# A change to a kernel

A Trainium2 kernel in Tile. Each change is traced through the code before it is run; then its result is given, and at the end why.

## The inputs

From the reference program:

~~~python
D_MODEL = 1024
BATCH = 1
SEQ = 256
DEPTH = 1
GRID_W = 64
CTX_LEN = 256
D_MIX = D_MODEL
N_MIXERS = 4
W_GROUP = D_MIX // N_MIXERS
N_SUB = 4
D_SUB = W_GROUP // N_SUB
OFF_A_X = 0
OFF_A_G = W_GROUP
OFF_B = 2 * W_GROUP
OFF_C = 3 * W_GROUP
OFF_D = 4 * W_GROUP
D_IN = 6 * W_GROUP
RG_CONV = 4
RG_C = 8.0
POOL_WINDOWS = (2, 4, 8, 16)
CONF_KERNEL = 31
N_EXPERTS = 32
TOP_K = 4
D_FF = D_MODEL
SWIGLU_LIMIT = 7.0
SWIGLU_ALPHA = 1.702
MOE_BLOCK = 256
EPS = 1e-6
kernel_name = "hybrid_rglru_pool_fourier_conformer_moe_dit"
_first_inputs = setup_inputs
_narrow_inputs = setup_inputs
~~~

## The kernel

This version passes the check below. Parts that the changes do not touch are left out, as marked.

~~~python
import numpy as np
import concourse.bass as bass
import concourse.tile as tile
from concourse import mybir
F32 = mybir.dt.float32
BF16 = mybir.dt.bfloat16
I32 = mybir.dt.int32
AF = mybir.ActivationFunctionType
ALU = mybir.AluOpType
ENG = mybir.EngineType
PSUM = bass.MemoryType.PSUM
P = 128
D = 1024
L = 256
KT = D // P
NE = 32
TOPK = 4
EPS = 1e-6
CAP = 64
MORE = 32
SLOT = 2048
NSLOT = 18
NCH = 12
W_OUT = [12, 14, 10, 11]
MODS = [0, 1, 2, 3, 9]
RING = [1, 2, 3, 9, 13, 15, 0, 8, 4, 6, 5, 7, 10, 14, 11, 12, 17, 16]
SHIFT = 4096.0
WINDOWS = (2, 4, 8, 16)
NTAP = 31
_VEC = {}
_n = 0
for _name, _w in (("c", 8), ("cc", 8), ("n1", 8), ("b_in", 12), ("caw", 16), ("cab", 4), ("br", 4), ("bi", 4),
                  ("lam", 4), ("bp", 2), ("ps", 2), ("bf", 2), ("cdw", 62), ("cdb", 2), ("lg", 2), ("lb", 2),
                  ("bpw", 2), ("brt", 32), ("n2", 8), ("bo", 8), ("invw", 2), ("edge", 32)):
    _VEC[_name] = (_n, _n + _w)
    _n += _w
NVEC = _n
M0 = NSLOT * SLOT
O_ID, O_IOTA, O_POSM, O_GATE, O_VEC = M0, M0 + 128, M0 + 384, M0 + 448, M0 + 512
O_FGB, O_G2B, O_H = M0 + 768, M0 + 1792, M0 + 2304
O_XE, O_XET, O_P, O_PG, O_S = M0 + 4352, M0 + 4864, M0 + 5376, M0 + 5888, M0 + 6144
O_GH, O_TH, O_UP, O_AT, O_O = M0 + 6656, M0 + 7168, M0 + 7680, M0 + 8192, M0 + 8704
O_VP, O_VPG, O_VS, O_VO, O_VXT = M0 + 9728, M0 + 9856, M0 + 10112, M0 + 10368, M0 + 11392
O_O2 = M0 + 11904
O_G2D = M0 + 12928
O_CL, O_SL, O_CS, O_ONE, O_BD, O_RC = M0 + 768, M0 + 1280, M0 + 1792, M0 + 2048, M0 + 2176, M0 + 3712
O_U32 = M0 + 4224
O_WPW, O_WRT, O_BM, O_SC = M0 + 4352, M0 + 4864, M0 + 5120, M0 + 7680
O_XA, O_GA, O_XB, O_XC = M0 + 7936, M0 + 8978, M0 + 9490, M0 + 10034
O_V, O_VT, O_ACC, O_TAP, O_PT = M0 + 10546, M0 + 11118, M0 + 11630, M0 + 12142, M0 + 12654
O_LB, O_ACC2 = M0 + 13744, M0 + 13808
O_SM = M0 + 14192
WORDS = M0 + 14448
O_XN, O_POS, O_MATS = M0 + 7936, M0 + 12032, M0 + 13312
O_BR, O_BP = M0 + 2176, M0 + 768
O_RT = M0 + 10546
def tile_hybrid_moe(tc, x, ctx, vec, mats, const, pos_col, pos_row, rows, bias, w_mod, w_in, w_out,
                    w_gu, w_down, out):
    nc = tc.nc
    pe, dve, act, pool, sp = nc.tensor, nc.vector, nc.scalar, nc.gpsimd, nc.sync
    with tc.tile_pool(name="big", bufs=1) as big, tc.tile_pool(name="acc", bufs=1, space=PSUM) as acc_pool, \
            tc.manual_schedule():
        B = big.tile([P, WORDS], F32, name="B")
        T = big.tile([96, 3072], BF16, name="T")
        E3 = big.tile([96, NE], BF16, name="E3")
        UB = big.tile([P, P], BF16, name="UB")
        OB = big.tile([P, P], BF16, name="OB")
        MB = big.tile([P, 2, NE], BF16, name="MB")
        CNT = big.tile([1, NE + 1], I32, name="CNT")
        bank = [acc_pool.tile([P, 512], F32, name=f"bank{i}") for i in range(8)]
        def R(off, n):
            return B[:, off:off + n]
        def slot(i):
            return R(i * SLOT, SLOT)
        ident = R(O_ID, 128)
        VEC = R(O_VEC, NVEC)
        def v(name, i=0, n=1):
            a, _ = _VEC[name]
            return VEC[:, a + i:a + i + n]
        half = lambda b, t: bank[b][:, 256 * t:256 * t + 256]
        cols2 = [slice(512 * q, 512 * q + 512) for q in range(2)]
        X = slot(17).rearrange("p (c d) -> p c d", c=2)
        CTX = slot(16).rearrange("p (c d) -> p c d", c=2)
        XT = slot(16).rearrange("p (k n) -> p k n", k=KT)
        YT = slot(17).rearrange("p (k n) -> p k n", k=KT)
        UT = R(14 * SLOT, 4096).rearrange("p (k n) -> p k n", k=KT)
        W_1 = R(8 * SLOT, 8 * 768).rearrange("p (k n) -> p k n", k=KT)
        W_2 = R(11 * SLOT, 8 * 768).rearrange("p (k n) -> p k n", k=KT)
        BMR = R(O_BM, 2048)
        BMA = BMR[:, 0:512].rearrange("p (h n) -> p h n", h=2)
        MB_, MC_, RWN = (BMR[:, 512 * i:512 * i + 512] for i in range(1, 4))
        pos1, pos2 = R(O_POS, 512), R(O_POS + 512, 512)
        rsel = R(O_POS + 1024, 384).rearrange("p (b n) -> p b n", b=3)
        SC = R(O_SC, 256).rearrange("p (k m) -> p k m", k=KT)
        SM = R(O_SM, 256)
        epsc, onec = SM[:, 0:1], SM[:, 3:4]
        MATS = R(O_MATS, 768)
        BD = R(O_BD, 1536).rearrange("p (i n) -> p i n", i=12)
        ONE = R(O_ONE, 128)
        CS = R(O_CS, 256).rearrange("p (b n) -> p b n", b=2)
        CL = R(O_CL, 512).rearrange("p (c n) -> p c n", c=2)
        SL = R(O_SL, 512).rearrange("p (c n) -> p c n", c=2)
        U32 = R(O_U32, 128)
        WPW = R(O_WPW, 512).rearrange("p (k n) -> p k n", k=2)
        WRT = R(O_WRT, 256).rearrange("p (k n) -> p k n", k=KT)
        BR = R(O_BR, 768)
        BP = R(O_BP, 1152).bitcast(BF16).rearrange("p (j n) -> p j n", j=3)
        G1c, GBc, A2c, SH2c = SM[:, 44:52], SM[:, 52:60], SM[:, 200:208], SM[:, 8:16]
        dve.memset(pos1[64:128, :], 0.0)
        dve.memset(pos2, 0.0)
        dve.memset(SC, 0.0)
        pool.memset(epsc, EPS)
        pool.memset(onec, 1.0)
        pool.memset(rsel, 0.0)
        for c in range(2):
            for h in range(2):
                r0 = 64 * c + 32 * h
                pool.memset(rsel[r0:r0 + 1, c, 64 * h:64 * h + 64], 1.0)
        pool.memset(BMR, 0.0)
        def load_mod(i):
            if i < KT:
                h, q = divmod(i, 4)
                for kl in range(2):
                    r0 = (2 * q + kl) * P
                    sp.dma_start(slot(i)[:, 1024 * kl:1024 * kl + 1024].rearrange("p (t n) -> p t n", t=2),
                                 w_mod[r0:r0 + P, 0:2048].rearrange("p (t h n) -> p t h n", t=2, h=2)[:, :, h, :])
            else:
                b, k = divmod(i, KT)
                sp.dma_start(slot(MODS[(i - KT) % 5]), w_mod[k * P:(k + 1) * P, b * 2048:(b + 1) * 2048])
        def load_in1(k):
            sp.dma_start(W_1[:, k, 0:256], w_in[k * P:(k + 1) * P, 0:256])
            sp.dma_start(W_1[:, k, 256:768], w_in[k * P:(k + 1) * P, 1024:1536])
        def load_in2(k):
            sp.dma_start(W_2[:, k, :], w_in[k * P:(k + 1) * P, 256:1024])
        sp.dma_start(ident, const[:, 0:128])
        sp.dma_start(VEC, vec)
        sp.dma_start(pos1[0:64, :], pos_col)
        for g in range(4):
            sp.dma_start(pos2[32 * g:32 * g + 1, :], pos_row[g:g + 1, :])
        sp.dma_start(BR, bias)
        sp.dma_start(CTX, ctx.rearrange("(c p) d -> p c d", p=P))
        sp.dma_start(X, x.rearrange("(c p) d -> p c d", p=P))
        for i in range(4):
            load_mod(i)
        for g in range(4):
            pool.dma_start(BMR[32 * g:32 * g + 1, :], rows[g:g + 1, :])
            pool.dma_start(BMR[32 * g + 1:32 * g + 2, 0:512], rows[g:g + 1, 0:512])
        for k in range(4):
            load_in1(k)
        sp.dma_start(U32, const[:, 128:256])
        for i in range(4, 8):
            load_mod(i)
        for k in range(4, 8):
            load_in1(k)
        t16 = SM[:, 16:32]
        sp_a, sp_b, sp_c, sp_d = (SM[:, 176 + 4 * i:180 + 4 * i] for i in range(4))
        act.activation(t16, v("c", 0, 16), AF.Tanh, scale=0.5)
        act.activation(sp_a, v("lam", 0, 4), AF.Abs)
# ... lines 159 to 165 left out
        def rsqrt_newton(y, w, t):
            act.activation(y, w, AF.Sqrt)
            dve.reciprocal(y, y)
            dve.tensor_tensor(out=t, in0=y, in1=y, op=ALU.mult)
            dve.tensor_tensor(out=t, in0=t, in1=w, op=ALU.mult)
            dve.tensor_scalar(t, t, -0.5, 1.5, op0=ALU.mult, op1=ALU.add)
            dve.tensor_tensor(out=y, in0=y, in1=t, op=ALU.mult)
# ... lines 173 to 176 left out
        XNS = [R(O_XN + 1024 * i, 1024) for i in range(4)]
        pair = lambda t, s: t[:, 2 * s:2 * s + 2]
        def norm1_sq(s, src):
            for c in range(2):
                act.activation(XNS[2 * s + c], src[:, c, :], AF.Square, accum_out=ss[:, 2 * s + c:2 * s + c + 1])
        def norm1(s, src):
            dve.tensor_scalar(pair(ss, s), pair(ss, s), 1.0 / D, EPS, op0=ALU.mult, op1=ALU.add)
            rsqrt_newton(pair(rs, s), pair(ss, s), pair(tn, s))
            act.activation(XNS[2 * s + 1], src[:, 1, :], AF.Copy, scale=rs[:, 2 * s + 1:2 * s + 2])
            dve.tensor_scalar(XNS[2 * s], src[:, 0, :], rs[:, 2 * s:2 * s + 1], None, op0=ALU.mult)
        def transposes(s, k2):
            ps = bank[3 + k2]
            for dk in range(2):
                k = 2 * k2 + dk
                for c in range(2):
                    pe.transpose(ps[:, dk * 256 + c * P:dk * 256 + (c + 1) * P],
                                 XNS[2 * s + c][:, k * P:(k + 1) * P], ident)
        def turned(s, k2, eng):
            dst, src = UT[:, 2 * k2:2 * k2 + 2, (1 - s) * 256:(2 - s) * 256], bank[3 + k2].rearrange("p (k n) -> p k n", k=2)
            if eng is act:
                act.activation(dst, src, AF.Copy)
            else:
                dve.tensor_copy(dst, src)
        def turned_x(k):
            dve.tensor_scalar(UT[:, k, 256:512], half(3 + k // 2, k % 2), A1c[:, k:k + 1], S1c[:, k:k + 1],
                              op0=ALU.mult, op1=ALU.add)
        def raw(k2):
            ps = bank[4 + k2 % 2]
            for dk in range(2):
                k = 2 * k2 + dk
                for c in range(2):
                    pe.transpose(ps[:, dk * 256 + c * P:dk * 256 + (c + 1) * P], X[:, c, k * P:(k + 1) * P], ident)
        def raw_keep(k2):
            ps = bank[4 + k2 % 2]
            act.activation(XT[:, 2 * k2:2 * k2 + 2, :], ps.rearrange("p (k n) -> p k n", k=2), AF.Copy)
# ... lines 212 to 215 left out
        def gemv_a(i):
            w = slot(i)
            for kl in range(2):
                k = 2 * (i % 4) + kl
                for g in range(4):
                    pe.matmul(bank[7][32 * g:32 * g + 32, 0:256], SC[:, k, :], w[:, kl * 1024 + g * 256:kl * 1024 + g * 256 + 256],
                              start=(k == 0), stop=(k == KT - 1))
        def mod_rows(h):
            dve.tensor_tensor(out=BMA[:, h, :], in0=bank[7][:, 0:256], in1=BMA[:, h, :], op=ALU.add)
        def mod_turn(h, tb):
            for j in range(2):
                pe.transpose(tb[:, j * P:(j + 1) * P], BMA[:, h, j * P:(j + 1) * P], ident)
        def mod_cols(h, tb):
            tc_ = tb[:, 0:256].rearrange("p (j g s) -> p j g s", j=2, g=4)
            for s in range(2):
                dve.scalar_tensor_tensor(A1v[:, s, h], tc_[:, :, 2:4, s], 1.0, N1v[:, h], op0=ALU.add, op1=ALU.mult)
                dve.tensor_copy(S1v[:, s, h], tc_[:, :, 0:2, s])
        def modulate(k, s, eng):
            dst = UT[:, k, (1 - s) * 256:(2 - s) * 256]
            a, b = A1c[:, 8 * s + k:8 * s + k + 1], S1c[:, 8 * s + k:8 * s + k + 1]
            if eng is act:
                act.activation(dst, dst, AF.Identity, scale=a, bias=b)
            else:
                eng.tensor_scalar(dst, dst, a, b, op0=ALU.mult, op1=ALU.add)
        def gemv(i):
            b, k = divmod(i, KT)
            w = slot(MODS[(i - KT) % 5])
            for g in range(4):
                pe.matmul(bank[7][32 * g:32 * g + 32, :], SC[:, k, :], w[:, g * 512:(g + 1) * 512],
                          start=(k == 0), stop=(k == KT - 1))
            if i + 5 < 24:
                load_mod(i + 5)
        def load_out(q):
            sp.dma_start(slot(W_OUT[q]).rearrange("p (k n) -> p k n", k=2),
                         w_out[256 * q:256 * q + 256, :].rearrange("(k p) n -> p k n", p=P))
        def w_out_k(k):
            return slot(W_OUT[k // 2])[:, (k % 2) * 1024:(k % 2) * 1024 + 1024]
# ... lines 253 to 307 left out
        XA_, DD = (0, 1), (8, 9, 10, 11)
        where = {0: (0, None), 1: (1, None), 8: (2, 0), 9: (2, 1), 10: (3, 0), 11: (3, 1),
                 6: (5, 0), 7: (5, 1), 2: (6, 0), 3: (6, 1), 4: (4, 0), 5: (4, 1)}
        def proj(n, k):
            b, t = where[n]
            if n in (0, 1):
                w = W_1[:, k, n * P:(n + 1) * P]
            elif n >= 8:
                w = W_1[:, k, (n - 6) * P:(n - 5) * P]
            else:
                w = W_2[:, k, (n - 2) * P:(n - 1) * P]
            if t is None:
                pe.matmul(bank[b], w, UT[:, k, :], start=(k == 0), stop=(k == KT - 1))
            else:
                pe.matmul(half(b, t), w, UT[:, k, 256:512], start=(k == 0 and t == 0), stop=(k == KT - 1 and t == 1))
        def tiles(ns, ks):
            for k in ks:
                for n in ns:
                    proj(n, k)
# ... lines 327 to 370 left out
        MV = MATS.rearrange("p (i n) -> p i n", i=12)
        for h in range(2):
            dve.tensor_copy(BD[64 * h:64 * h + 64, :, 64 * h:64 * h + 64], MV[64 * h:64 * h + 64, :, :])
        XA = R(O_XA, 1042).rearrange("p (t n) -> p t n", t=2)
# ... lines 375 to 377 left out
        V = R(O_V, 572).rearrange("p (t n) -> p t n", t=2)
        XB = R(O_XB, 544).rearrange("p (t n) -> p t n", t=2)
# ... lines 380 to 386 left out
        def bin_(n):
            return v("b_in", n, 1)
        def xa_view(t):
            return XA[:, t, 3:521].rearrange("p (s l) -> p s l", s=2)[:, :, 0:256]
        def two(ap):
            return ap.rearrange("p (s l) -> p s l", s=2)
        VT = R(O_VT, 512).rearrange("p (t n) -> p t n", t=2)
# ... lines 394 to 410 left out
        def lru_gates(i):
            d, t = order[i]
            n = 2 * d + t
            for q in range(2):
                pe.matmul(bank[2 * (i % 2) + q], BD[:, 4 * q + n, :], sets[i][0], start=True, stop=True)
        def lru_tanh(i):
            d, t = order[i]
            n = 2 * d + t
            for q in range(2):
                act.activation(sets[i][1 + q], bank[2 * (i % 2) + q], AF.Tanh, scale=0.5, bias=brh[:, 4 * q + n:4 * q + n + 1])
            act.activation(sets[i][3], sets[i][1], AF.Tanh, scale=sp2[:, n:n + 1], bias=sp2[:, n:n + 1])
            act.activation(sets[i][1], sets[i][1], AF.Exp, scale=sp4n[:, n:n + 1], bias=sp4n[:, n:n + 1])
        def lru_mid(i):
            xc, r, ig, a = sets[i]
            dve.scalar_tensor_tensor(a, r, 1.0, a, op0=ALU.add, op1=ALU.mult)
            dve.scalar_tensor_tensor(ig, ig, 1.0, xc, op0=ALU.add, op1=ALU.mult)
            dve.scalar_tensor_tensor(r, a, -2.0, a, op0=ALU.add, op1=ALU.mult)
            act.activation(a, a, AF.Copy, scale=-1.0, bias=1.0)
        def lru_sqrt(i):
            act.activation(sets[i][1], sets[i][1], AF.Sqrt, scale=-0.25)
        def lru_scan(i):
            xc, r, ig, a = sets[i]
            d, _ = order[i]
            dve.tensor_tensor(out=ig, in0=r, in1=ig, op=ALU.mult)
            if d == 0:
                dve.tensor_tensor_scan(xc, a, ig, 0.0, op0=ALU.mult, op1=ALU.add)
            else:
                dve.tensor_tensor_scan(xc[:, ::-1], a[:, ::-1], ig[:, ::-1], 0.0, op0=ALU.mult, op1=ALU.add)
        ACC = R(O_ACC, 512).rearrange("p (t n) -> p t n", t=2)
        ACC2, ACC3 = R(O_ACC2, 256), R(8 * SLOT + 1536, 256)
        sums = {(0, 0): ACC[:, 0, :], (1, 0): ACC[:, 1, :], (0, 1): ACC3, (1, 1): ACC2}
        turns = [(t, j) for j2 in range(0, NTAP, 2) for j in (j2, j2 + 1) if j < NTAP for t in range(2)]
        done = [0]
        def taps(n):
            while done[0] < min(n, len(turns)):
                t, j = turns[done[0]]
                done[0] += 1
                src, dst, w = V[:, t, j:j + 256], sums[t, j % 2], wdh[:, 2 * j + t:2 * j + t + 1]
                if j == 0:
                    dve.tensor_scalar(dst, src, w, v("cdb", t), op0=ALU.mult, op1=ALU.add)
                elif j == 1:
                    dve.tensor_scalar(dst, src, w, None, op0=ALU.mult)
                else:
                    dve.scalar_tensor_tensor(dst, src, w, dst, op0=ALU.mult, op1=ALU.add)
        def taps_sum():
            for t in range(2):
                dve.tensor_tensor(out=sums[t, 0], in0=sums[t, 0], in1=sums[t, 1], op=ALU.add)
        GA, XC = R(O_GA, 512), R(O_XC, 512)
        Z = R(8 * SLOT, 1024).rearrange("p (c t n) -> p c t n", c=2, t=2)
        GU = R(8 * SLOT + 1024, 512)
        RC = R(O_RC, 512).rearrange("p (t n) -> p t n", t=2)
        VC, SQ, SI = R(O_VT, 512), R(O_XC, 512), R(O_TAP, 512)
        hlf = lambda ap, t: ap[:, 256 * t:256 * t + 256]
        def out_mm(k, first=False):
            for i in range(KT):
                pe.matmul(half(i // 2, i % 2), w_out_k(k)[:, i * P:(i + 1) * P], YT[:, k, :],
                          start=(first and i % 2 == 0), stop=False)
        wt, dn, by_halves = {}, {}, {}
        nxt = [0]
        stream = [(e, k) for e in range(NE - 2) for k in range(NCH)]
        stream += [(e, k) for ks in (range(KT), range(KT, NCH)) for e in (NE - 2, NE - 1) for k in ks]
        def load_chunk(i, e, k, halves=False):
            by_halves[e] = halves
            s = slot(RING[i % NSLOT])
            j = k - KT
            if k < KT:
                sp.dma_start(s, w_gu[e, k * P:(k + 1) * P, :])
                wt[e, k] = s
            elif halves:
                q, h = divmod(j, 2)
                n = 2 if j == 3 else 1
                for b in range(n):
                    kb = 4 // n
                    r0 = 512 * h + kb * P * b
                    sp.dma_start(s[:, 512 * kb * b:512 * kb * (b + 1)].rearrange("p (k n) -> p k n", k=kb),
                                 w_down[e, r0:r0 + kb * P, 512 * q:512 * q + 512].rearrange("(k p) n -> p k n", p=P))
                for b in range(4):
                    dn[e, 4 * h + b, q] = s[:, 512 * b:512 * b + 512]
            else:
                sp.dma_start(s, w_down[e, 256 * j:256 * j + 256, :].rearrange("(p k) n -> p (k n)", k=2))
                for b in range(4):
                    dn[e, 2 * j + b // 2, b % 2] = s[:, 512 * b:512 * b + 512]
        def load_to(n):
            while nxt[0] < min(n, NE * NCH):
                e, k = stream[nxt[0]]
                load_chunk(nxt[0], e, k, e == NE - 1)
                nxt[0] += 1
        ln_b = (5, 4)
        def ln_mean(t):
            pe.matmul(half(ln_b[t], 0), ONE, ACC[:, t, :], start=True, stop=True)
            dve.tensor_tensor(out=hlf(VC, t), in0=ACC[:, t, :], in1=half(ln_b[t], 0), op=ALU.subtract)
            act.activation(hlf(SQ, t), hlf(VC, t), AF.Square)
        def ln_var(t):
            pe.matmul(half(ln_b[t], 0), ONE, hlf(SQ, t), start=True, stop=True)
            act.activation(hlf(SQ, t), half(ln_b[t], 0), AF.Sqrt, bias=epsc)
        def ln_scale(t):
            dve.tensor_tensor(out=hlf(VC, t), in0=hlf(VC, t), in1=hlf(SQ, t), op=ALU.mult)
            dve.tensor_scalar(hlf(VC, t), hlf(VC, t), lgh[:, t:t + 1], lgh[:, 2 + t:3 + t], op0=ALU.mult, op1=ALU.add)
        def gemvs(*ks):
            for i in ks:
                gemv(i)
        tiles(XA_, (4, 5, 6, 7))
        dve.tensor_scalar(xa_view(0), two(bank[0]), bin_(0), None, op0=ALU.add)
        act.activation(xa_view(1), two(bank[1]), AF.Identity, bias=bin_(1))
# ... lines 515 to 569 left out
        PT = R(O_PT, 1088).rearrange("p (b n) -> p b n", b=4)
        edge = v("edge", 0, 32).rearrange("p (t b n) -> p t b n", t=2, b=2)
        for t in range(2):
# ... lines 573 to 580 left out
            for p0, s in ((0, s2), (64, s4)):
                rows_ = slice(p0, p0 + 64)
                ends = s[rows_, 8:264].rearrange("p (b n) -> p b n", b=32)[:, 0::31, :]
                pool.tensor_tensor(out=ends, in0=ends, in1=edge[rows_, t], op=ALU.mult)
        ln_mean(0)
        ln_mean(1)
        gemvs(21, 22)
        load_to(3)
        lru_mid(2)
        lru_mid(3)
        tiles((2, 3), range(4))
# ... lines 592 to 622 left out
        jg = lambda ap: ap.rearrange("p (g j) -> p j g", g=2)
        dve.tensor_copy(jg(G1c), tm[:, :, 0:2, 0])
        dve.tensor_copy(jg(SH2c), tm[:, :, 2:4, 0])
        dve.tensor_tensor(out=GBc, in0=G1c, in1=v("bo", 0, 8), op=ALU.mult)
# ... lines 627 to 653 left out
        LB = R(O_LB, 32)
        for k in range(KT):
            w = WRT[:, k, :]
            if k == 0:
                dve.tensor_scalar(LB, w, SH2c[:, 0:1], None, op0=ALU.mult)
            else:
                dve.scalar_tensor_tensor(LB, w, SH2c[:, k:k + 1], LB, op0=ALU.mult, op1=ALU.add)
        tm = bank[7].rearrange("p (j g m) -> p j g m", j=4, g=4)
        dve.scalar_tensor_tensor(jg(A2c), tm[:, :, 0:2, 0], 1.0, jg(v("n2", 0, 8)), op0=ALU.add, op1=ALU.mult)
        dve.tensor_tensor(out=WRT, in0=WRT, in1=A2c.unsqueeze(2).to_broadcast([P, KT, NE]), op=ALU.mult)
        out_mm(7)
        pe.matmul(bank[6][:, 0:32], onec.to_broadcast([P, P]), LB, start=True, stop=True)
        dve.tensor_tensor(out=LB, in0=bank[6][:, 0:32], in1=v("brt", 0, 32), op=ALU.add)
        load_to(13)
        ssq, rs2, tn2 = SM[:, 240:246].rearrange("p (b c) -> p b c", b=3), SM[:, 246:248], SM[:, 60:62]
        H = R(O_H, 2048).rearrange("p (c d) -> p c d", c=2)
        N = [[bank[4 + 2 * c + q] for q in range(2)] for c in range(2)]
        Y = [[bank[2], bank[3]], [bank[6], bank[7]]]
        rt = R(O_RT, 572)
        LT = rt[:, 0:256]
        LG = rt[:, 256:320].rearrange("p (c e) -> p c e", c=2)
        M8 = rt[:, 320:336].rearrange("p (c e) -> p c e", c=2)
        MK = rt[:, 336:400].rearrange("p (c e) -> p c e", c=2)
        EX = rt[:, 400:464].rearrange("p (c e) -> p c e", c=2)
        nm, sm, rsm = rt[:, 464:466], rt[:, 466:468], rt[:, 468:470]
        jk = R(O_ACC, 512)
        GT = R(O_GATE, 64).rearrange("p (c e) -> p c e", c=2)
        PM = R(O_POSM, 64).rearrange("p (c e) -> p c e", c=2)
        LR = bank[1][:, 0:64].rearrange("p (c e) -> p c e", c=2)
        CN = bank[1][:, 128:160]
        pos = bank[1][:, 256:320].rearrange("p (c e) -> p c e", c=2)
        def finish(b):
            for i in (2 * b, 2 * b + 1):
                for k in range(2):
                    pe.matmul(half(b, i % 2), w_out_k(k)[:, i * P:(i + 1) * P], YT[:, k, :],
                              start=False, stop=(k == 1 and i % 2 == 1))
            for i in (2 * b, 2 * b + 1):
                dve.scalar_tensor_tensor(XT[:, i, :], half(b, i % 2), G1c[:, i:i + 1], XT[:, i, :],
                                         op0=ALU.mult, op1=ALU.add)
        def natural(i):
            for c in range(2):
                pe.transpose(N[c][i // 4][:, (i % 4) * P:(i % 4 + 1) * P], XT[:, i, c * P:(c + 1) * P], ident)
        def seed(c):
            for i in range(KT):
                pe.matmul(Y[c][i // 4][:, (i % 4) * P:(i % 4 + 1) * P], XT[:, i, c * P:(c + 1) * P], ident,
                          start=(i % 4 == 0), stop=False)
        def logits(k):
            g = k % 4
            pe.matmul(bank[0][32 * g:32 * g + 32, 0:256], WRT[:, k, :], XT[:, k, :], start=(k < 4), stop=(k >= 4))
        def squares(b, q, a, z):
            for c in range(2):
                act.activation(jk[:, a:z], N[c][q][:, a:z], AF.Square, scale=D ** -0.5, accum_out=ssq[:, b, c:c + 1])
# ... lines 706 to 745 left out
        def gates(c):
            dve.tensor_tensor_reduce(out=EX[:, c, :], in0=EX[:, c, :], in1=MK[:, c, :], op0=ALU.mult, op1=ALU.add,
                                     scale=1.0, scalar=0.0, accum_out=sm[:, c:c + 1])
            dve.reciprocal(rsm[:, c:c + 1], sm[:, c:c + 1])
            dve.tensor_scalar(GT[:, c, :], EX[:, c, :], rsm[:, c:c + 1], None, op0=ALU.mult)
# ... lines 751 to 766 left out
        XE = R(O_XE, 512)
        XET = R(O_XET, 512).rearrange("p (j n) -> p j n", j=4)
        VXT = R(O_VXT, 256).rearrange("p (j n) -> p j n", j=2)
        PP = [R(O_P + 256 * i, 256).rearrange("p (c e s) -> p c e s", c=2, e=2) for i in range(2)]
        PGf = R(O_PG, 256)
        SS = [R(O_S + 256 * i, 256) for i in range(2)]
        GH, TH, UP = R(O_GH, 512), R(O_TH, 512), R(O_UP, 512)
        AT = R(O_AT, 512).rearrange("p (j n) -> p j n", j=4)
        OP = [R(O_O, 1024), R(O_O2, 1024)]
        VP = R(O_VP, 64).rearrange("p (c s) -> p c s", c=2)
        VAT = R(O_AT, 256).rearrange("p (j n) -> p j n", j=4)
        VPG = R(O_VPG, 256).rearrange("p (c s) -> p c s", c=2)
        VS, VO = R(O_VS, 256), R(O_VO, 1024)
        AT2 = R(O_P, 512).rearrange("p (j n) -> p j n", j=4)
        G0, G1 = bank[4], bank[5]
        mis = [bank[0], bank[1]]
        def one_hot(pr):
            p = PP[pr % 2]
            e0 = 2 * pr
            dve.tensor_tensor(out=p, in0=iota[:, 0:CAP].unsqueeze(1).unsqueeze(1).to_broadcast([P, 2, 2, CAP]),
                              in1=PM[:, :, e0:e0 + 2].unsqueeze(3).to_broadcast([P, 2, 2, CAP]), op=ALU.is_equal)
        def gated(pr):
            p = PP[pr % 2]
            e0 = 2 * pr
            dve.tensor_tensor(out=PGf.rearrange("p (c e s) -> p c e s", c=2, e=2), in0=p,
                              in1=GT[:, :, e0:e0 + 2].unsqueeze(3).to_broadcast([P, 2, 2, CAP]), op=ALU.mult)
        def s_pair(pg, dst, ps):
            for c in range(2):
                pe.transpose(ps[:, c * P:(c + 1) * P], pg[:, c * P:(c + 1) * P], ident)
            act.activation(dst, ps[:, 0:256], AF.Copy)
        def pick(p):
            for c in range(2):
                for g in range(2):
                    pe.matmul(mis[0][64 * g:64 * g + 64, :], p[:, c, :], H[:, c, 512 * g:512 * g + 512],
                              start=(c == 0), stop=(c == 1))
        def picked():
            act.activation(XE, mis[0], AF.Copy)
        def turn_rows(dst, ps):
            for j in range(4):
                pe.transpose(ps[:, j * P:(j + 1) * P], XE[:, j * P:(j + 1) * P], ident)
            d4 = dst.rearrange("p j (g s) -> p j g s", g=2)
            dve.tensor_tensor(out=d4, in0=ps.rearrange("p (j g s) -> p j g s", j=4, g=2),
                              in1=jg(A2c).unsqueeze(3).to_broadcast([P, 4, 2, CAP]), op=ALU.mult)
            dve.tensor_tensor(out=d4, in0=d4, in1=jg(SH2c).unsqueeze(3).to_broadcast([P, 4, 2, CAP]), op=ALU.add)
        def bias_mm(dst, e, col, g):
            pe.matmul(dst[64 * g:64 * g + 64, :], E3[:, e:e + 1].to_broadcast([96, CAP]), T[:, col:col + 512],
                      start=True, stop=False)
        def gate_up(e, xt):
            for b, dst in enumerate((G0, G1)):
                for g in range(2):
                    bias_mm(dst, e, b * 1024 + g * 512, g)
            for k in range(KT):
                w = wt[e, k]
                for b, dst in enumerate((G0, G1)):
                    for g in range(2):
                        pe.matmul(dst[64 * g:64 * g + 64, :], xt[:, k % 4, (k // 4) * 64:(k // 4) * 64 + 64],
                                  w[:, b * 1024 + g * 512:b * 1024 + g * 512 + 512], start=False, stop=(k == KT - 1))
        def swiglu():
            dve.tensor_scalar(GH, G0, 7.0, 0.5, op0=ALU.min, op1=ALU.mult)
            act.activation(TH, GH, AF.Tanh, scale=1.702)
            dve.tensor_scalar(UP, G1, 7.0, -7.0, op0=ALU.min, op1=ALU.max)
            dve.scalar_tensor_tensor(UP, UP, 1.0, GH, op0=ALU.add, op1=ALU.mult)
            dve.scalar_tensor_tensor(UP, TH, 1.0, UP, op0=ALU.add, op1=ALU.mult)
        def act_cols(e, j):
            if by_halves[e]:
                return UP[:, j * P:(j + 1) * P]
            return UP[:, 256 * (j // 2):256 * (j // 2) + 256].rearrange("p (n k) -> p k n", k=2)[:, j % 2, :]
        def turn_act(e, at):
            for j in range(4):
                pe.transpose(mis[0][:, j * P:(j + 1) * P], act_cols(e, j), ident)
            act.activation(at, mis[0].rearrange("p (j n) -> p j n", j=4), AF.Copy)
        def down(e, dst):
            for g in range(2):
                bias_mm(dst, e, 2048 + g * 512, g)
            for k in range(KT):
                for g in range(2):
                    pe.matmul(dst[64 * g:64 * g + 64, :], AT[:, k % 4, (k // 4) * 64:(k // 4) * 64 + 64],
                              dn[e, k, g], start=False, stop=(k == KT - 1))
        def down_half(e, q, ks):
            dst = mis[1 - q]
            for g in range(2):
                if ks[0] == 0:
                    col = 2048 + 512 * q + 256 * g
                    pe.matmul(dst[64 * g:64 * g + 64, 0:256], E3[:, e:e + 1].to_broadcast([96, CAP]), T[:, col:col + 256],
                              start=True, stop=False)
            for k in ks:
                for g in range(2):
                    pe.matmul(dst[64 * g:64 * g + 64, 0:256], AT2[:, k % 4, (k // 4) * 64:(k // 4) * 64 + 64],
                              dn[e, k, q][:, 256 * g:256 * g + 256], start=False, stop=(k == KT - 1))
        def keep_half(q):
            for g in range(2):
                a = 512 * q + 256 * g
                dve.tensor_tensor(out=OP[1][64:128, a:a + 256], in0=mis[1 - q][64 * g:64 * g + 64, 0:256],
                                  in1=G2D[64 * g:64 * g + 64, q, :], op=ALU.mult)
        def keep(dst, p0, ps):
            for g in range(2):
                dve.tensor_tensor(out=dst[p0:p0 + 64, 512 * g:512 * g + 512], in0=ps[64 * g:64 * g + 64, :],
                                  in1=G2B[64 * g:64 * g + 64, :], op=ALU.mult)
        def scatter_part(s, o, c, q, a=0, b=512, last=False):
            pe.matmul(Y[c][q][:, a:b], s[:, c * P:(c + 1) * P], o[:, 512 * q + a:512 * q + b], start=False, stop=last)
        def scatter(s, o):
            for c in range(2):
                for q in range(2):
                    scatter_part(s, o, c, q)
        def block(e, base):
            n = MORE
            quarter = [slice(n * g, n * g + n) for g in range(4)]
            dve.tensor_tensor(out=VP, in0=iota[:, base:base + n].unsqueeze(1).to_broadcast([P, 2, n]),
                              in1=PM[:, :, e:e + 1].to_broadcast([P, 2, n]), op=ALU.is_equal)
            dve.tensor_tensor(out=VPG[:, :, 0:n], in0=VP, in1=GT[:, :, e:e + 1].to_broadcast([P, 2, n]), op=ALU.mult)
            for c in range(2):
                for g in range(4):
                    pe.matmul(mis[0][quarter[g], 0:256], VP[:, c, :], H[:, c, 256 * g:256 * g + 256],
                              start=(c == 0), stop=(c == 1))
            act.activation(XE[:, 0:256], mis[0][:, 0:256], AF.Copy)
            for j in range(2):
                pe.transpose(mis[0][:, j * P:(j + 1) * P], XE[:, j * P:(j + 1) * P], ident)
            v4 = VXT.rearrange("p j (g s) -> p j g s", g=4)
            of = lambda ap: ap.rearrange("p (g j) -> p j g", g=4).unsqueeze(3).to_broadcast([P, 2, 4, n])
            dve.tensor_tensor(out=v4, in0=mis[0][:, 0:256].rearrange("p (j g s) -> p j g s", j=2, g=4), in1=of(A2c), op=ALU.mult)
            dve.tensor_tensor(out=v4, in0=v4, in1=of(SH2c), op=ALU.add)
            for g in range(4):
                pe.matmul(G0[quarter[g], :], E3[:, e:e + 1].to_broadcast([96, n]), T[:, 512 * g:512 * g + 512],
                          start=True, stop=False)
            for k in range(KT):
                for g in range(4):
                    pe.matmul(G0[quarter[g], :], VXT[:, k % 2, n * (k // 2):n * (k // 2) + n],
                              wt[e, k][:, 512 * g:512 * g + 512], start=False, stop=(k == KT - 1))
            lo = slice(0, 64)
            dve.tensor_scalar(GH[lo, :], G0[lo, :], 7.0, 0.5, op0=ALU.min, op1=ALU.mult)
            act.activation(TH[lo, :], GH[lo, :], AF.Tanh, scale=1.702)
            dve.tensor_scalar(UP[lo, :], G0[64:128, :], 7.0, -7.0, op0=ALU.min, op1=ALU.max)
            dve.scalar_tensor_tensor(UP[lo, :], UP[lo, :], 1.0, GH[lo, :], op0=ALU.add, op1=ALU.mult)
            dve.scalar_tensor_tensor(UP[lo, :], TH[lo, :], 1.0, UP[lo, :], op0=ALU.add, op1=ALU.mult)
            s_pair(R(O_VPG, 256), VS, G1)
            for j in range(4):
                pe.transpose(mis[0][:, 64 * j:64 * j + 64], act_cols(e, j)[lo, :], ident[lo, 0:64])
            act.activation(VAT, mis[0][:, 0:256].rearrange("p (j n) -> p j n", j=4), AF.Copy)
            for g in range(4):
                pe.matmul(G0[quarter[g], 0:256], E3[:, e:e + 1].to_broadcast([96, n]),
                          T[:, 2048 + 256 * g:2304 + 256 * g], start=True, stop=False)
            for k in range(KT):
                for g in range(4):
                    a = 256 * (g % 2)
                    pe.matmul(G0[quarter[g], 0:256], VAT[:, k % 4, n * (k // 4):n * (k // 4) + n],
                              dn[e, k, g // 2][:, a:a + 256], start=False, stop=(k == KT - 1))
            for g in range(4):
                a = 256 * (g % 2)
                dve.tensor_tensor(out=VO[0:n, 256 * g:256 * g + 256], in0=G0[quarter[g], 0:256],
                                  in1=G2B[quarter[g], a:a + 256], op=ALU.mult)
            scatter(VS, VO)
# ... lines 918 to 920 left out
        gates(1)
        cm = SM[0:1, 2:3]
        dve.tensor_copy(CNT[:, 0:NE], CN[0:1, :])
        dve.tensor_reduce(out=cm, in_=CN[0:1, :], op=ALU.max, axis=mybir.AxisListType.X)
        c30 = CN[0:1, :][:, NE - 2:NE - 1]
        dve.tensor_scalar(cm, c30, float(MORE), cm, op0=ALU.add, op1=ALU.max)
        dve.tensor_copy(CNT[:, NE:NE + 1], cm)
        pick(PP[0][:, :, 0, :])
        picked()
        turn_rows(XET, mis[1])
        seed(1)
        pool.memset(VPG, 0.0)
        pool.memset(VO, 0.0)
        load_to(NSLOT)
        parts = [(0, 0), (0, 1), (1, 0), (1, 1)]
        for e in range(NE - 1):
            pr, par = divmod(e, 2)
            if e < NE - 2:
                r = nc.values_load(CNT[0:1, e:e + 1], min_val=0, max_val=L, engines=engines)
            if e > 0:
                down(e - 1, mis[1])
                load_to(e * NCH + NSLOT)
            if e < NE - 2:
                with tc.If(r > CAP):
                    block(e, CAP)
            if e > 0:
                keep(OP[(e - 1) // 2 % 2], 64 * ((e - 1) % 2), mis[1])
            mine = parts if e == NE - 2 else parts[3:] if par else parts[:3]
            adds = [lambda c=c, q=q: scatter_part(SS[(pr - 1) % 2], OP[(pr - 1) % 2], c, q) for c, q in mine]
            adds = adds if pr > 0 else []
            gate_up(e, XET)
            if e == NE - 2:
                load_to(NE * NCH)
            pick(PP[(e + 1) // 2 % 2][:, :, (e + 1) % 2, :])
            swiglu()
            picked()
            for f in adds[:1]:
                f()
            turn_rows(XET, mis[1])
            turn_act(e, AT)
            for f in adds[1:]:
# ... lines 962 to 986 left out
        more = engines + [ENG.SP]
        r = nc.values_load(CNT[0:1, NE:NE + 1], min_val=0, max_val=L + MORE, engines=more)
        with tc.If(r > CAP + MORE):
            for e in range(NE):
                base = CAP if e == NE - 2 else CAP + MORE
                r = nc.values_load(CNT[0:1, e:e + 1], min_val=0, max_val=L, engines=more)
                with tc.If(r > base):
                    for k in range(NCH):
                        load_chunk(k, e, k)
                    block(e, base)
                    for b in range(base + MORE, L, MORE):
                        with tc.If(r > b):
# ... lines 999 to 1007 left out
        def squares(c, q):
            act.activation(jk[:, cols2[q]], Y[c][q], AF.Square, scale=D ** -0.5, accum_out=ss3[:, 2 * c + q:2 * c + q + 1])
        def weigh(c, q):
            dve.tensor_tensor(out=fin[:, c, cols2[q]], in0=Y[c][q], in1=FGB[:, cols2[q]], op=ALU.mult)
        def mean(c):
            dve.tensor_scalar(ss3[:, 2 * c:2 * c + 1], ss3[:, 2 * c:2 * c + 1], ss3[:, 2 * c + 1:2 * c + 2], EPS,
                              op0=ALU.add, op1=ALU.add)
            act.activation(rs3[:, c:c + 1], ss3[:, 2 * c:2 * c + 1], AF.Sqrt)
        def newton(c):
            w_, r_, t_ = ss3[:, 2 * c:2 * c + 1], rs3[:, c:c + 1], tn3[:, c:c + 1]
            dve.reciprocal(r_, r_)
            dve.scalar_tensor_tensor(t_, r_, w_, r_, op0=ALU.mult, op1=ALU.mult)
            dve.tensor_scalar(t_, t_, -0.5, 1.5, op0=ALU.mult, op1=ALU.add)
            return r_, t_
# ... lines 1022 to 1041 left out
    def emb(p):
        ang = (p.astype(f)[:, None] * omega[None, :]).astype(f)
        return np.concatenate([np.sin(ang), np.cos(ang)], axis=-1).astype(f)
# ... lines 1045 to 1056 left out
    invw, edge = np.zeros((128, 2)), np.zeros((128, 2, 2, 8))
# ... lines 1058 to 1060 left out
        rows = slice(64 * (g % 2), 64 * (g % 2) + 64)
# ... lines 1062 to 1064 left out
    return pos_col, pos_row, const, np.concatenate([invw, edge.reshape(128, 32)], axis=1).astype(f)
def _layout(i):
    def cols(a, n=None):
        return a.reshape(-1, 128).transpose(1, 0)
    pos_col, pos_row, const, vconst = _constants()
    vec = np.concatenate([
        cols(i["c"][0]), cols(i["c_ctx"]), cols(i["norm1_g"][0]), cols(i["b_in"][0]),
        cols(i["conv_a_w"][0]), cols(i["conv_a_b"][0]), cols(i["b_rg_r"][0]), cols(i["b_rg_i"][0]),
        cols(i["rg_lambda"][0]), cols(i["b_pool"][0]), cols(i["pool_scale"][0]), cols(i["b_four"][0]),
        cols(i["conv_d_w"][0]), cols(i["conv_d_b"][0]), cols(i["ln_d_g"][0]), cols(i["ln_d_b"][0]),
        cols(i["b_pw"][0]), np.broadcast_to(i["b_router"][0][None, :], (128, NE)),
        cols(i["norm2_g"][0]), cols(i["b_out"][0]), vconst], axis=1)
    def blocks(a):
        return a.reshape(-1, 2, 64, 64).transpose(1, 2, 0, 3).reshape(128, -1)
    mats = np.concatenate([
        blocks(i["w_rg_r"][0]), blocks(i["w_rg_i"][0]), blocks(i["w_pool"][0]), blocks(i["w_four"][0]),
        i["w_pw"][0].reshape(2, 128, 256).transpose(1, 0, 2).reshape(128, 512),
        i["w_router"][0].reshape(8, 128, NE).transpose(1, 0, 2).reshape(128, 256)], axis=1)
    fg = np.concatenate([np.zeros((2, 512), np.float32), i["final_norm_g"].reshape(2, 512)], axis=0)
    bm = i["b_mod"][0].reshape(3, 4, 512)
    ba = i["b_mod"][0][0:2048].reshape(2, 2, 2, 256).transpose(0, 2, 1, 3).reshape(4, 512)
    rows = np.concatenate([ba, bm[1], bm[2], fg], axis=1)
    bias = np.concatenate([i["b_gu"][0], i["b_down"][0]], axis=1).reshape(NE, 4, 768).transpose(1, 0, 2).reshape(128, 768)
    return {
        "x": i["x"][0], "ctx": i["ctx"][0], "vec": vec, "mats": mats, "const": const,
        "pos_col": pos_col, "pos_row": pos_row, "rows": rows, "bias": bias,
        "w_mod": i["w_mod"][0], "w_in": i["w_in"][0], "w_out": i["w_out"][0],
        "w_gu": i["w_gu"][0], "w_down": i["w_down"][0],
    }
def kernel(**inputs):
# ... lines 1095 to 1099 left out
    for name, a in _layout(given).items():
        a = np.ascontiguousarray(a)
        arrays[f"in_{name}_dram"] = a
        args.append(nc.dram_tensor(f"in_{name}_dram", a.shape, mybir.dt.from_np(a.dtype), kind="ExternalInput").ap())
    args.append(nc.dram_tensor("out_0_dram", (L, D), F32, kind="ExternalOutput").ap())
# ... lines 1105 to 1109 left out
~~~

## The check

Each version is built for the chip and then run in the instruction-level simulator with its race detector on. The run must end, and the outputs must be finite and agree with the reference within bounds. A version can fail by a data race, a semaphore race, a deadlock, NaN or inf, wrong values, a read of memory that it has not written, or a refusal by the build. The simulator fills memory that was never written with NaN and refuses most reads of bytes that still belong to an earlier tile. Tile gives a tile its slot at its first write; tiles of one tag take their slots in the order in which the code first writes them, while other ready work may be reordered; a deadlock over slots is found when the kernel is built.

## Change 1, to the kernel above

~~~diff
--- before.py
+++ after.py
@@ -20,10 +20,11 @@
 MORE = 32
 SLOT = 2048
 NSLOT = 18
-NCH = 12
-W_OUT = [12, 14, 10, 11]
-MODS = [0, 1, 2, 3, 9]
-RING = [1, 2, 3, 9, 13, 15, 0, 8, 4, 6, 5, 7, 10, 14, 11, 12, 17, 16]
+NUN = 6
+NPAIR = NSLOT // 2
+W_OUT = [12, 13, 10, 11]
+MODS = [0, 2, 3, 1, 9]
+RING = [1, 0, 7, 4, 2, 3, 5, 6, 8]
 SHIFT = 4096.0
 WINDOWS = (2, 4, 8, 16)
 NTAP = 31
@@ -31,7 +32,7 @@
 _n = 0
 for _name, _w in (("c", 8), ("cc", 8), ("n1", 8), ("b_in", 12), ("caw", 16), ("cab", 4), ("br", 4), ("bi", 4),
                   ("lam", 4), ("bp", 2), ("ps", 2), ("bf", 2), ("cdw", 62), ("cdb", 2), ("lg", 2), ("lb", 2),
-                  ("bpw", 2), ("brt", 32), ("n2", 8), ("bo", 8), ("invw", 2), ("edge", 32)):
+                  ("bpw", 2), ("brt", 32), ("n2", 8), ("bo", 8), ("invw", 2), ("edge", 32), ("n2s", 8)):
     _VEC[_name] = (_n, _n + _w)
     _n += _w
 NVEC = _n
@@ -87,8 +88,8 @@
         W_1 = R(8 * SLOT, 8 * 768).rearrange("p (k n) -> p k n", k=KT)
         W_2 = R(11 * SLOT, 8 * 768).rearrange("p (k n) -> p k n", k=KT)
         BMR = R(O_BM, 2048)
-        BMA = BMR[:, 0:512].rearrange("p (h n) -> p h n", h=2)
-        MB_, MC_, RWN = (BMR[:, 512 * i:512 * i + 512] for i in range(1, 4))
+        BMA = BMR[:, 512:1024].rearrange("p (h n) -> p h n", h=2)
+        MB_, MC_, RWN = (BMR[:, 512 * i:512 * i + 512] for i in (2, 3, 0))
         pos1, pos2 = R(O_POS, 512), R(O_POS + 512, 512)
         rsel = R(O_POS + 1024, 384).rearrange("p (b n) -> p b n", b=3)
         SC = R(O_SC, 256).rearrange("p (k m) -> p k m", k=KT)
@@ -106,6 +107,7 @@
         BR = R(O_BR, 768)
         BP = R(O_BP, 1152).bitcast(BF16).rearrange("p (j n) -> p j n", j=3)
         G1c, GBc, A2c, SH2c = SM[:, 44:52], SM[:, 52:60], SM[:, 200:208], SM[:, 8:16]
+        A2s, SH2s = SM[:, 208:216], SM[:, 216:224]
         dve.memset(pos1[64:128, :], 0.0)
         dve.memset(pos2, 0.0)
         dve.memset(SC, 0.0)
@@ -144,7 +146,7 @@
             load_mod(i)
         for g in range(4):
             pool.dma_start(BMR[32 * g:32 * g + 1, :], rows[g:g + 1, :])
-            pool.dma_start(BMR[32 * g + 1:32 * g + 2, 0:512], rows[g:g + 1, 0:512])
+            pool.dma_start(BMR[32 * g + 1:32 * g + 2, 512:1024], rows[g:g + 1, 512:1024])
         for k in range(4):
             load_in1(k)
         sp.dma_start(U32, const[:, 128:256])
@@ -467,33 +469,37 @@
                           start=(first and i % 2 == 0), stop=False)
         wt, dn, by_halves = {}, {}, {}
         nxt = [0]
-        stream = [(e, k) for e in range(NE - 2) for k in range(NCH)]
-        stream += [(e, k) for ks in (range(KT), range(KT, NCH)) for e in (NE - 2, NE - 1) for k in ks]
-        def load_chunk(i, e, k, halves=False):
+        stream = [(e, u) for e in range(NE - 2) for u in range(NUN)]
+        stream += [(e, u) for us in (range(4), range(4, NUN)) for e in (NE - 2, NE - 1) for u in us]
+        def load_unit(i, e, u, halves=False):
             by_halves[e] = halves
-            s = slot(RING[i % NSLOT])
-            j = k - KT
-            if k < KT:
-                sp.dma_start(s, w_gu[e, k * P:(k + 1) * P, :])
-                wt[e, k] = s
+            s = R(2 * RING[i % NPAIR] * SLOT, 2 * SLOT)
+            if u < 4:
+                sp.dma_start(s, w_gu[e, 256 * u:256 * u + 256, :].rearrange("(p k) n -> p (k n)", k=2))
+                for b in range(2):
+                    wt[e, 2 * u + b] = s[:, 2048 * b:2048 * b + 2048]
             elif halves:
-                q, h = divmod(j, 2)
-                n = 2 if j == 3 else 1
-                for b in range(n):
-                    kb = 4 // n
-                    r0 = 512 * h + kb * P * b
-                    sp.dma_start(s[:, 512 * kb * b:512 * kb * (b + 1)].rearrange("p (k n) -> p k n", k=kb),
-                                 w_down[e, r0:r0 + kb * P, 512 * q:512 * q + 512].rearrange("(k p) n -> p k n", p=P))
+                q = u - 4
+                for h in range(2):
+                    n = 2 if q * h else 1
+                    for b in range(n):
+                        kb = 4 // n
+                        r0 = 512 * h + kb * P * b
+                        a = 2048 * h + 512 * kb * b
+                        sp.dma_start(s[:, a:a + 512 * kb].rearrange("p (k n) -> p k n", k=kb),
+                                     w_down[e, r0:r0 + kb * P, 512 * q:512 * q + 512].rearrange("(k p) n -> p k n", p=P))
+                for k in range(KT):
+                    dn[e, k, q] = s[:, 512 * k:512 * k + 512]
+            else:
+                h = u - 4
+                sp.dma_start(s, w_down[e, 512 * h:512 * h + 512, :].rearrange("(p k) n -> p (k n)", k=4))
                 for b in range(4):
-                    dn[e, 4 * h + b, q] = s[:, 512 * b:512 * b + 512]
-            else:
-                sp.dma_start(s, w_down[e, 256 * j:256 * j + 256, :].rearrange("(p k) n -> p (k n)", k=2))
-                for b in range(4):
-                    dn[e, 2 * j + b // 2, b % 2] = s[:, 512 * b:512 * b + 512]
+                    for q in range(2):
+                        dn[e, 4 * h + b, q] = s[:, 1024 * b + 512 * q:1024 * b + 512 * q + 512]
         def load_to(n):
-            while nxt[0] < min(n, NE * NCH):
-                e, k = stream[nxt[0]]
-                load_chunk(nxt[0], e, k, e == NE - 1)
+            while nxt[0] < min(n, NE * NUN):
+                e, u = stream[nxt[0]]
+                load_unit(nxt[0], e, u, e == NE - 1)
                 nxt[0] += 1
         ln_b = (5, 4)
         def ln_mean(t):
@@ -585,7 +591,7 @@
         ln_mean(0)
         ln_mean(1)
         gemvs(21, 22)
-        load_to(3)
+        load_to(1)
         lru_mid(2)
         lru_mid(3)
         tiles((2, 3), range(4))
@@ -664,7 +670,7 @@
         out_mm(7)
         pe.matmul(bank[6][:, 0:32], onec.to_broadcast([P, P]), LB, start=True, stop=True)
         dve.tensor_tensor(out=LB, in0=bank[6][:, 0:32], in1=v("brt", 0, 32), op=ALU.add)
-        load_to(13)
+        load_to(6)
         ssq, rs2, tn2 = SM[:, 240:246].rearrange("p (b c) -> p b c", b=3), SM[:, 246:248], SM[:, 60:62]
         H = R(O_H, 2048).rearrange("p (c d) -> p c d", c=2)
         N = [[bank[4 + 2 * c + q] for q in range(2)] for c in range(2)]
@@ -803,11 +809,23 @@
             act.activation(XE, mis[0], AF.Copy)
         def turn_rows(dst, ps):
             for j in range(4):
-                pe.transpose(ps[:, j * P:(j + 1) * P], XE[:, j * P:(j + 1) * P], ident)
+                cols = XE[:, 256 * (j // 2):256 * (j // 2) + 256].rearrange("p (n k) -> p k n", k=2)[:, j % 2, :]
+                pe.transpose(ps[:, j * P:(j + 1) * P], cols, ident)
             d4 = dst.rearrange("p j (g s) -> p j g s", g=2)
             dve.tensor_tensor(out=d4, in0=ps.rearrange("p (j g s) -> p j g s", j=4, g=2),
-                              in1=jg(A2c).unsqueeze(3).to_broadcast([P, 4, 2, CAP]), op=ALU.mult)
-            dve.tensor_tensor(out=d4, in0=d4, in1=jg(SH2c).unsqueeze(3).to_broadcast([P, 4, 2, CAP]), op=ALU.add)
+                              in1=jg(A2s).unsqueeze(3).to_broadcast([P, 4, 2, CAP]), op=ALU.mult)
+            dve.tensor_tensor(out=d4, in0=d4, in1=jg(SH2s).unsqueeze(3).to_broadcast([P, 4, 2, CAP]), op=ALU.add)
+        def strided():
+            for i, rows_ in enumerate((MC_[0:64, :], MB_[64:128, :])):
+                for j in range(4):
+                    a = 256 * (j // 2)
+                    pe.transpose((G1, G0)[i][:, 64 * j:64 * j + 64],
+                                 rows_[:, a:a + 256].rearrange("p (n k) -> p k n", k=2)[:, j % 2, :],
+                                 ident[64 * i:64 * i + 64, 64 * i:64 * i + 64])
+        def strided_cols():
+            ta, ts = (b[:, 0:256].rearrange("p (j g m) -> p j g m", j=4, g=2) for b in (G1, G0))
+            dve.scalar_tensor_tensor(jg(A2s), ta[:, :, :, 0], 1.0, jg(v("n2s", 0, 8)), op0=ALU.add, op1=ALU.mult)
+            dve.tensor_copy(jg(SH2s), ts[:, :, :, 0])
         def bias_mm(dst, e, col, g):
             pe.matmul(dst[64 * g:64 * g + 64, :], E3[:, e:e + 1].to_broadcast([96, CAP]), T[:, col:col + 512],
                       start=True, stop=False)
@@ -830,7 +848,7 @@
         def act_cols(e, j):
             if by_halves[e]:
                 return UP[:, j * P:(j + 1) * P]
-            return UP[:, 256 * (j // 2):256 * (j // 2) + 256].rearrange("p (n k) -> p k n", k=2)[:, j % 2, :]
+            return UP.rearrange("p (n k) -> p k n", k=4)[:, j, :]
         def turn_act(e, at):
             for j in range(4):
                 pe.transpose(mis[0][:, j * P:(j + 1) * P], act_cols(e, j), ident)
@@ -880,11 +898,11 @@
                               start=(c == 0), stop=(c == 1))
             act.activation(XE[:, 0:256], mis[0][:, 0:256], AF.Copy)
             for j in range(2):
-                pe.transpose(mis[0][:, j * P:(j + 1) * P], XE[:, j * P:(j + 1) * P], ident)
+                pe.transpose(mis[0][:, j * P:(j + 1) * P], XE[:, 0:256].rearrange("p (n k) -> p k n", k=2)[:, j, :], ident)
             v4 = VXT.rearrange("p j (g s) -> p j g s", g=4)
             of = lambda ap: ap.rearrange("p (g j) -> p j g", g=4).unsqueeze(3).to_broadcast([P, 2, 4, n])
-            dve.tensor_tensor(out=v4, in0=mis[0][:, 0:256].rearrange("p (j g s) -> p j g s", j=2, g=4), in1=of(A2c), op=ALU.mult)
-            dve.tensor_tensor(out=v4, in0=v4, in1=of(SH2c), op=ALU.add)
+            dve.tensor_tensor(out=v4, in0=mis[0][:, 0:256].rearrange("p (j g s) -> p j g s", j=2, g=4), in1=of(A2s), op=ALU.mult)
+            dve.tensor_tensor(out=v4, in0=v4, in1=of(SH2s), op=ALU.add)
             for g in range(4):
                 pe.matmul(G0[quarter[g], :], E3[:, e:e + 1].to_broadcast([96, n]), T[:, 512 * g:512 * g + 512],
                           start=True, stop=False)
@@ -927,11 +945,13 @@
         dve.tensor_copy(CNT[:, NE:NE + 1], cm)
         pick(PP[0][:, :, 0, :])
         picked()
+        strided()
+        strided_cols()
         turn_rows(XET, mis[1])
         seed(1)
         pool.memset(VPG, 0.0)
         pool.memset(VO, 0.0)
-        load_to(NSLOT)
+        load_to(NPAIR)
         parts = [(0, 0), (0, 1), (1, 0), (1, 1)]
         for e in range(NE - 1):
             pr, par = divmod(e, 2)
@@ -939,7 +959,7 @@
                 r = nc.values_load(CNT[0:1, e:e + 1], min_val=0, max_val=L, engines=engines)
             if e > 0:
                 down(e - 1, mis[1])
-                load_to(e * NCH + NSLOT)
+                load_to(e * NUN + NPAIR)
             if e < NE - 2:
                 with tc.If(r > CAP):
                     block(e, CAP)
@@ -950,7 +970,7 @@
             adds = adds if pr > 0 else []
             gate_up(e, XET)
             if e == NE - 2:
-                load_to(NE * NCH)
+                load_to(NE * NUN)
             pick(PP[(e + 1) // 2 % 2][:, :, (e + 1) % 2, :])
             swiglu()
             picked()
@@ -991,8 +1011,8 @@
                 base = CAP if e == NE - 2 else CAP + MORE
                 r = nc.values_load(CNT[0:1, e:e + 1], min_val=0, max_val=L, engines=more)
                 with tc.If(r > base):
-                    for k in range(NCH):
-                        load_chunk(k, e, k)
+                    for u in range(NUN):
+                        load_unit(u, e, u)
                     block(e, base)
                     for b in range(base + MORE, L, MORE):
                         with tc.If(r > b):
@@ -1073,7 +1093,8 @@
         cols(i["rg_lambda"][0]), cols(i["b_pool"][0]), cols(i["pool_scale"][0]), cols(i["b_four"][0]),
         cols(i["conv_d_w"][0]), cols(i["conv_d_b"][0]), cols(i["ln_d_g"][0]), cols(i["ln_d_b"][0]),
         cols(i["b_pw"][0]), np.broadcast_to(i["b_router"][0][None, :], (128, NE)),
-        cols(i["norm2_g"][0]), cols(i["b_out"][0]), vconst], axis=1)
+        cols(i["norm2_g"][0]), cols(i["b_out"][0]), vconst,
+        i["norm2_g"][0].reshape(4, 128, 2).transpose(1, 0, 2).reshape(128, 8)], axis=1)
     def blocks(a):
         return a.reshape(-1, 2, 64, 64).transpose(1, 2, 0, 3).reshape(128, -1)
     mats = np.concatenate([
@@ -1083,7 +1104,7 @@
     fg = np.concatenate([np.zeros((2, 512), np.float32), i["final_norm_g"].reshape(2, 512)], axis=0)
     bm = i["b_mod"][0].reshape(3, 4, 512)
     ba = i["b_mod"][0][0:2048].reshape(2, 2, 2, 256).transpose(0, 2, 1, 3).reshape(4, 512)
-    rows = np.concatenate([ba, bm[1], bm[2], fg], axis=1)
+    rows = np.concatenate([fg, ba, bm[1], bm[2]], axis=1)
     bias = np.concatenate([i["b_gu"][0], i["b_down"][0]], axis=1).reshape(NE, 4, 768).transpose(1, 0, 2).reshape(128, 768)
     return {
         "x": i["x"][0], "ctx": i["ctx"][0], "vec": vec, "mats": mats, "const": const,
~~~

### Trace

1. Hunks in order.
- Constants: `NUN=6`, `NPAIR=9`, new `W_OUT`, `MODS`, `RING` (pairs of slots).
- `_VEC` gains `n2s`, 8 columns.
- `BMA`, `MB_`, `MC_`, `RWN` move inside `BMR`, and the pool DMA of the second row follows.
- `A2s`, `SH2s` take SM 208:224.
- `load_chunk` becomes `load_unit` (two slots per unit), with `load_to` 1, 6, `NPAIR`, `e*NUN+NPAIR`, `NE*NUN`.
- `turn_rows`, `block` and `act_cols` use strided columns.
- New `strided`/`strided_cols` use banks 4 and 5.
- The tail reloads units. The host side extends `vec` and reorders `rows`.

2. Does `VEC` still fit? The old widths sum to 226, so `NVEC` is 234. `O_VEC` is M0+512, ending at M0+746, below M0+768. The host appends `n2s` after `vconst` (invw, edge), the same order as `_VEC`. `reshape(4,128,2).transpose(1,0,2)` gives column 2u+b = norm2_g[256u+2p+b].

3. `BMR` against `rows`. The host now gives fg, ba, bm[1], bm[2] at 0, 512, 1024, 1536. `RWN` is index 0, `BMA` is 512:1024, `MB_` index 2, `MC_` index 3: each name keeps its content. The row 32g+1 copy takes 512:1024, which is ba again.

4. Who overwrites `MB_`/`MC_` before `strided` reads them? `MB_` is M0+6144..6656, which is `O_S`; `MC_` is M0+6656..7168, which is `O_GH`. `GH` is first written in `swiglu` or `block`, both later. `SS` is written from `PGf`, which needs `GT`; `GT[:,1]` appears only in `gates(1)`, and from there to `strided()` the printed lines are counts, `pick`, `picked`. So no useful `SS[0]` can be earlier. `PP[0]`, `PP[1]` and `PGf` lie in 5376..6144, now RWN/BMA. `XET` ends at 5376, inside RWN, and is written after. The lines that spread RWN into `FGB` and that sum the gemv into `MB_`/`MC_` are left out; whether `FGB` is formed before `one_hot(0)` is not visible.

5. `strided` shapes. i=0: `MC_[0:64]`, strided to [64,128], with `ident[0:64,0:64]`, out `G1[:, 64j:64j+64]`. i=1: `MB_[64:128]` with `ident[64:128,64:128]`, out `G0`. Could two row tiles write one bank, the collision that the Trainium skill's PSUM page warns about? Rows 0..63 go only to bank 5 and rows 64..127 only to bank 4. The operands start at partitions 0 and 64, both legal. Old contents of banks 4 and 5 are `N[0]`, from which H comes, and H is already consumed by `pick`; Tile orders the accesses.

6. `strided_cols`. `ta` is 256 columns as (j=4, g=2, m=32), taking m=0. That is source partition 32g, the scale row for d=512g+.., at column 256(j//2)+2n+j%2. The printed `A2c` line takes g 0:2 of its tile as scale, and `SH2c` takes g 2:4 as shift, which matches MC_ 0:64 and MB_ 64:128. Column 4g+j of `n2s` is norm2_g[512g+256(j//2)+2p+j%2]: equal. One PSUM input per DVE instruction.

7. Gate contraction. The load `(p k) n -> p (k n)`, k=2, puts row 256u+2p+b in `wt[e,2u+b]`. `XET[n,j,g,s]` is H column 512g+256(j//2)+2n+j%2. For k=4g+j, u=2g+j//2 and b=j%2: the indices agree. Trips k=0: 2n; k=3: 256+2n+1; k=7: 768+2n+1. In `block`, XE quarter g holds 256g+; `VXT[n,j]` is 256g+2n+j, k=2g+j, u=g; `of(A2s)` reads column 2g+j. Agreed.

8. Down contraction. Unit 4+h holds row 512h+4p+b at 1024b. `act_cols` with k=4 gives f=512g+4n+j, and k=4g+j uses h=g, b=j. Agreed, also with `[lo,:]` in `block`, where partition 32g+s carries f=512g+... For the halves expert: s[512k] holds row 128k+p; h=1,q=1 splits into kb=2 at 2048 and 3072, rows 512 and 768. That matches contiguous `act_cols`.

9. Ring reuse. At trip e, after `down(e-1)`, loading goes to unit 6e+8, which replaces unit 6e-1, the last one of e-1. At e=1: units 9..14 replace 0..5, all expert 0. At e=15: 93..98 replace 84..89, expert 14. At e=30: 183..188 replace 174..179, expert 29; the stream gives e30 u0-3 = 180..183, e31 u0-3 = 184..187, e30 u4 = 188. After `gate_up(30)`, 189..191 replace 180..182, already read. Each expert's six units are loaded before its `block`. Tail units 0..5 use distinct pairs.

10. First loads. `load_to(1)` fills slots 2 and 3. With `MODS=[0,2,3,1,9]`, gemv 19 uses slot 2, 20 slot 3, 21 slot 1, 22 slot 9, 23 slot 0; `gemvs(21,22)` stands before, so 19 and 20 are expected to be done (their calls are left out). `gemv(i)` and `load_mod(i+5)` share one slot, after the matmuls. `load_to(6)` adds pairs 0, 7, 4, 2, 3: slots 0, 1, 14, 15, 8, 9, 4..7. Is 14 free there? It is UT; the old code overwrote it with `W_OUT[1]` before `out_mm(2)`, and slot 15 was loaded at this same point. Every other slot in the list was in the old first thirteen. Slots 10..13 and 16, 17 wait for `load_to(9)`, after `seed(1)`, the last printed reader of XT; `finish` reads slot 12 earlier.

11. Two moved targets rest on hidden lines. `load_out(1)` now fills slot 13, which is W_2 words 4096..6143 (k=5 tail to 7); it must follow the last `proj` on those k. `load_mod(9..11)` now goes to slots 2, 3, 1, where `gemv_a(1..3)` read; it must follow them in program order. If either came early, values would be wrong rather than racing, because Tile inserts the waits. The calls are left out, so nothing is concluded. SM 208:224 likewise shows no printed clash; `A2c` ends at 208 and `ssq` begins at 240.

12. Access legality. Units are 4096 words per partition, within the 18 slots; `B` keeps its size. DMAs have 128 partitions outermost and contiguous runs. `turn_rows`' strided PE reads step elements only inside the partition.

13. Weighing: every printed permutation matches on both sides of its contraction, and ring reuse is ordered. The riskiest new access is the late read of `MB_`/`MC_`, closed by `gates(1)` standing before any use of `O_S` and `O_GH`. What remains includes slot 13, the MODS order and where `FGB` is formed, all in unseen lines, which would show as wrong values. The forecast is a pass.

Verdict before the run: it passes the check (chance of passing: 77 in 100).

### Result

The version passed the check. It also gave the right result on a Trainium2 chip.

## Why change 1 passed

A near version failed with a data race:

~~~text
PsumBankConflict: PSUM bank conflict (core 0): PE WRITE(bank5_75) and the earlier PE WRITE(bank5_75) both use PSUM bank 5, partitions 0-31, and nothing orders them: the earlier instruction is PE instruction #440 and engine PE is only synchronized with PE instructions through #432. PSUM collision: two Tensor Engine matmuls from different row tiles (stationary operands at SBUF partitions 0 and 64, tiling mode 64x128) write the same PSUM bank quadrant (partitions 0-127 and 0-127) without ordering. The PE array runs different row tiles of one tiling mode concurrently; on trn2 this is NRT error 1004 (PSUM_COLLISION) at 4 or more fp32 columns per matmul and silently wrong sums at 1-2 columns.
[cut]
~~~

From that version to this one (the hunks that bear on the fault; 3 others are left out):

~~~diff
--- before.py
+++ after.py
@@ -89,6 +89,6 @@
         W_2 = R(11 * SLOT, 8 * 768).rearrange("p (k n) -> p k n", k=KT)
         BMR = R(O_BM, 2048)
-        BMA = BMR[:, 0:512].rearrange("p (h n) -> p h n", h=2)
-        MB_, MC_, RWN = (BMR[:, 512 * i:512 * i + 512] for i in range(1, 4))
+        BMA = BMR[:, 512:1024].rearrange("p (h n) -> p h n", h=2)
+        MB_, MC_, RWN = (BMR[:, 512 * i:512 * i + 512] for i in (2, 3, 0))
         pos1, pos2 = R(O_POS, 512), R(O_POS + 512, 512)
         rsel = R(O_POS + 1024, 384).rearrange("p (b n) -> p b n", b=3)
@@ -820,11 +820,11 @@
                 for j in range(4):
                     a = 256 * (j // 2)
-                    pe.transpose(G1[:, 256 * i + 64 * j:256 * i + 64 * j + 64],
+                    pe.transpose((G1, G0)[i][:, 64 * j:64 * j + 64],
                                  rows_[:, a:a + 256].rearrange("p (n k) -> p k n", k=2)[:, j % 2, :],
                                  ident[64 * i:64 * i + 64, 64 * i:64 * i + 64])
         def strided_cols():
-            t2 = G1.rearrange("p (i j g m) -> p i j g m", i=2, j=4, g=2)
-            dve.scalar_tensor_tensor(jg(A2s), t2[:, 0, :, :, 0], 1.0, jg(v("n2s", 0, 8)), op0=ALU.add, op1=ALU.mult)
-            dve.tensor_copy(jg(SH2s), t2[:, 1, :, :, 0])
+            ta, ts = (b[:, 0:256].rearrange("p (j g m) -> p j g m", j=4, g=2) for b in (G1, G0))
+            dve.scalar_tensor_tensor(jg(A2s), ta[:, :, :, 0], 1.0, jg(v("n2s", 0, 8)), op0=ALU.add, op1=ALU.mult)
+            dve.tensor_copy(jg(SH2s), ts[:, :, :, 0])
         def bias_mm(dst, e, col, g):
             pe.matmul(dst[64 * g:64 * g + 64, :], E3[:, e:e + 1].to_broadcast([96, CAP]), T[:, col:col + 512],
~~~

The place most likely to break is `strided()`. It transposes `MC_[0:64, :]` and `MB_[64:128, :]`, so its stationary operands start at partitions 0 and 64: two row tiles of one tiling mode. The line that keeps it right is `pe.transpose((G1, G0)[i][:, 64 * j:64 * j + 64], ...`: row tile 0 writes only `bank[5]`, row tile 64 only `bank[4]`.

The near version wrote both into `G1`, at `256 * i + 64 * j`. Its message names that: two PE writes to bank 5 from "SBUF partitions 0 and 64, tiling mode 64x128", with nothing ordering them. Disjoint columns do not help, since the collision is per bank and quadrant. The rule stands in the message and on the Trainium skill's PSUM page, which says different row tiles may not access one bank at the same time.

`strided_cols` follows the split: `ta` reads `G1`, `ts` reads `G0`. The diff also moves `MB_` and `MC_` to indices 2 and 3 of `BMR`, the words of `O_S` and `O_GH`; in the near version `MB_` at index 1 lay on `O_P` and `O_PG`, where `PP[1]` and `PGf` are written. No run shown isolates that overlap, nor the change of `MODS`.

The trace in hindsight. The forecast was right. Step 5 decided it: it asked whether two row tiles write one bank and closed it with the bank 5 / bank 4 split, the fault of the near version.

Step 4 is right in "`XET` ends at 5376, inside RWN": RWN is M0+5120 to 5632, so `XET`, 4864 to 5376, does end inside it; recounted, that stands. Its "`PP[0]`, `PP[1]` and `PGf` lie in 5376..6144, now RWN/BMA" also recounts right (BMA 5632 to 6144). 

Steps 4, 10 and 11 rested partly on left-out lines: where `FGB` is formed, the calls for gemv 19 and 20, `load_out(1)` and the early `load_mod` calls. The pass settles those doubts for the simulator; the chip's right result agrees.

To carry over. When PE transposes or matmuls of one tiling mode read operands starting at different partition halves and nothing orders them, check that the row tiles do not write the same PSUM bank quadrant, as by giving each row tile its own PSUM bank; disjoint columns of one bank do not separate them.
